# A change to a kernel

A Trainium2 kernel in raw Bass. Each change is traced through the code before it is run; then its result is given, and at the end why.

## The inputs

From the reference program:

~~~python
D_MODEL = 1024
BATCH = 1
SEQ = 1024
DEPTH = 2
N_MIXERS = 2
N_ATTN_LAYERS = (DEPTH + 1) // 2
N_MLSTM_LAYERS = DEPTH // 2
ATTN_HEADS = 16
ATTN_HEAD_DIM = D_MODEL // ATTN_HEADS
DILATION_PATTERNS = ((128, 1), (512, 4), (2048, 16))
N_GROUPS = len(DILATION_PATTERNS)
ATTN_GROUP_WIDTH = ATTN_HEADS * ATTN_HEAD_DIM
ATTN_IN_WIDTH = 3 * N_GROUPS * ATTN_GROUP_WIDTH
REL_BUCKETS = 32
REL_MAX_DISTANCE = 2048
MLSTM_HEADS = 4
MLSTM_V_DIM = D_MODEL // MLSTM_HEADS
MLSTM_QK_DIM = MLSTM_V_DIM // 2
MLSTM_CHUNK = 64
CONV_WIDTH = 4
MLSTM_QK_WIDTH = 2 * MLSTM_HEADS * MLSTM_QK_DIM
MLSTM_VW = MLSTM_HEADS * MLSTM_V_DIM
MLSTM_IN_WIDTH = MLSTM_QK_WIDTH + MLSTM_VW + D_MODEL + 2 * MLSTM_HEADS
D_FF = 4 * D_MODEL
EPS = 1e-6
kernel_name = "hybrid_dilated_attn_mlstm_trunk"
_drawn_inputs = setup_inputs
def setup_inputs(seed: int = 0) -> dict:
    key = jax.random.key(seed)
    ks = jax.random.split(key, 20)
    f32 = jnp.float32
    res_scale = (2.0 * DEPTH) ** -0.5
    nrm = lambda k, shape, sc: jax.random.normal(k, shape, f32) * sc
    f_bias = jnp.linspace(3.0, 6.0, MLSTM_HEADS, dtype=f32)
    gate_bias = jnp.concatenate([
        nrm(ks[9], (N_MLSTM_LAYERS, MLSTM_HEADS), 0.1),
        f_bias[None] + nrm(ks[10], (N_MLSTM_LAYERS, MLSTM_HEADS), 0.1)], axis=-1)
    return {
        "x": nrm(ks[0], (BATCH, SEQ, D_MODEL), 1.0),
        "mixer_norm": 1.0 + nrm(ks[1], (DEPTH, D_MODEL), 0.02),
        "mlp_norm": 1.0 + nrm(ks[2], (DEPTH, D_MODEL), 0.02),
        "rel_bias": nrm(ks[3], (REL_BUCKETS, N_GROUPS, ATTN_HEADS), 0.5),
        "attn_w_in": nrm(ks[4], (N_ATTN_LAYERS, D_MODEL, ATTN_IN_WIDTH), D_MODEL ** -0.5),
        "attn_q_gain": 1.0 + nrm(ks[5], (N_ATTN_LAYERS, N_GROUPS, ATTN_HEAD_DIM), 0.02),
        "attn_k_gain": 1.0 + nrm(ks[6], (N_ATTN_LAYERS, N_GROUPS, ATTN_HEAD_DIM), 0.02),
        "attn_w_out": nrm(ks[7], (N_ATTN_LAYERS, ATTN_GROUP_WIDTH, D_MODEL), ATTN_GROUP_WIDTH ** -0.5 * res_scale),
        "mlstm_w_in": nrm(ks[8], (N_MLSTM_LAYERS, D_MODEL, MLSTM_IN_WIDTH), D_MODEL ** -0.5),
        "mlstm_gate_bias": gate_bias,
        "mlstm_conv_w": nrm(ks[11], (N_MLSTM_LAYERS, CONV_WIDTH, MLSTM_QK_WIDTH), CONV_WIDTH ** -0.5),
        "mlstm_conv_b": nrm(ks[12], (N_MLSTM_LAYERS, MLSTM_QK_WIDTH), 0.02),
        "mlstm_out_gain": 1.0 + nrm(ks[13], (N_MLSTM_LAYERS, MLSTM_HEADS, MLSTM_V_DIM), 0.02),
        "mlstm_w_out": nrm(ks[14], (N_MLSTM_LAYERS, MLSTM_VW, D_MODEL), MLSTM_VW ** -0.5 * res_scale),
        "mlp_w_in": nrm(ks[15], (DEPTH, D_MODEL, D_FF), D_MODEL ** -0.5),
        "mlp_w_out": nrm(ks[16], (DEPTH, D_FF, D_MODEL), D_FF ** -0.5 * res_scale),
    }
def setup_inputs(seed=0):
    import zlib
    import numpy as np
    out = dict(_drawn_inputs(seed))
    spreads = {}
    factors = {'mixer_norm': 7.587,
     'mlp_norm': 3.364,
     'attn_q_gain': 8.0,
     'attn_k_gain': 8.0,
     'mlstm_conv_b': 200.0,
     'mlstm_out_gain': 186.36}
    for name, (base, spread) in spreads.items():
        noise = np.random.default_rng([zlib.crc32(name.encode()), seed]).standard_normal(out[name].shape)
        drawn = base * np.exp(spread * noise) if base else spread * noise
        out[name] = __import__('jax').numpy.asarray(drawn.astype(out[name].dtype))
    for name, factor in factors.items():
        out[name] = (out[name] * factor).astype(out[name].dtype)
    return out
~~~

## The kernel

This version passes the check below. Parts that the changes do not touch are left out, as marked.

~~~python
import math
from contextlib import ExitStack, contextmanager
import numpy as np
import concourse.bass as bass
from concourse import mybir
F32 = mybir.dt.float32
F32R = mybir.dt.float32r
ALU = mybir.AluOpType
ACT = mybir.ActivationFunctionType
AX = mybir.AxisListType
P = 128
DM = 1024
SEQ = 1024
KT = DM // P
TT = SEQ // P
HALF = 512
# ... lines 17 to 20 left out
HD = DM // HEADS
PAIRS = HEADS // 2
SECTIONS = PAIRS * NG
# ... lines 24 to 27 left out
MH = 4
DK = 128
DV = 256
CHUNKS = SEQ // P
# ... lines 32 to 48 left out
def split_matmul(pe, out, a_hi, a_lo, b_hi, b_lo, first, last):
    pe.matmul(out, a_hi, b_hi, start=first, stop=False)
    pe.matmul(out, a_hi, b_lo, start=False, stop=False)
    return pe.matmul(out, a_lo, b_hi, start=False, stop=last)
# ... lines 53 to 77 left out
def phase_semaphores(nc, prefix, earlier=()):
    made = list(earlier)
    def sem(name):
        made.append(nc.alloc_semaphore(name=prefix + name))
        return made[-1]
    yield sem
    nc.clear_and_free_semaphores(made)
    nc.all_engine_barrier()
# ... lines 86 to 92 left out
EARLY = KT // 2
# ... lines 94 to 96 left out
        sb = lambda n, s: ctx.enter_context(nc.sbuf_tensor(n, s, F32))
# ... lines 98 to 103 left out
        sb = lambda n, s, d=F32: ctx.enter_context(nc.sbuf_tensor(n, s, d, side="right"))
        self.w1 = sb("w1_hi", [P, KT, W3], F32R), sb("w1_lo", [P, KT, W3], F32R)
        self.raw = sb("raw", [P, 4, W3])
# ... lines 107 to 109 left out
        sb = lambda n, s, d: ctx.enter_context(nc.sbuf_tensor(n, s, d))
        self.w0 = sb("w0_hi", [P, KT, W3], F32R), sb("w0_lo", [P, KT, W3], F32R)
class FirstProjection:
    def __init__(self, nc, ctx, x_dram, xT, w_out, mlp_gain, mixer_gain):
        sb = lambda n, s, d=F32: ctx.enter_context(nc.sbuf_tensor(f"first_{n}", s, d))
        self.x_dram, self.xT, self.mlp_gain, self.mixer_gain = x_dram, xT, mlp_gain, mixer_gain
        self.sems = []
        self.stream = WeightStream(nc, ctx, self.sem_of(nc), "first", [w_out[n] for n in range(KT)])
        self.w7_hi, self.w7_lo = sb("w7_hi", [P, EARLY, P], F32R), sb("w7_lo", [P, EARLY, P], F32R)
        self.gain = sb("gain", [P, 2, KT])
        sb("gain_pad", [P, 112])
        self.w7_hi_done, self.w7_lo_done = self.sem_of(nc)("w7_hi_done"), self.sem_of(nc)("w7_lo_done")
    def sem_of(self, nc):
        def sem(name):
            self.sems.append(nc.alloc_semaphore(name="first_" + name))
            return self.sems[-1]
        return sem
    def load(self, sp, n):
        if 2 <= n < EARLY + 2:
            sp.wait_ge(self.w7_lo_done, n - 1)
        self.stream.load(sp, n)
    def high(self, act, n):
        raw = self.stream.raw[:, n % 2, (KT - 1) * P:KT * P]
        act.wait_ge(self.stream.raw_in[n % 2], 16 * (n // 2 + 1))
        act.copy(self.w7_hi[:, n, :], raw).then_inc(self.w7_hi_done, 1)
        act.copy(self.stream.hi[:, n % 2, :], self.stream.raw[:, n % 2, :]).then_inc(self.stream.hi_done, 1)
    def low(self, pool, n):
        raw = self.stream.raw[:, n % 2, (KT - 1) * P:KT * P]
        pool.wait_ge(self.w7_hi_done, n + 1)
        pool.tensor_tensor(self.w7_lo[:, n, :], raw, self.w7_hi[:, n, :].bitcast(F32), ALU.subtract).then_inc(self.w7_lo_done, 1)
        self.stream.low(pool, n)
def attention_phase(nc, ones, ident, buffers, first, banks, total, norm_gain, hT_hi, hT_lo, x_dram, x_rows, rel_bias, onehot, wqkv,
                    q_gain, k_gain, bias_dram, yT_dram):
    with ExitStack() as ctx:
        sb = lambda n, s, d=F32: ctx.enter_context(nc.sbuf_tensor(n, s, d))
        sem = ctx.enter_context(phase_semaphores(nc, "at_"))
        raw, sq, v_out = buffers.raw, buffers.sq, buffers.v_out
        w_hi, w_lo = (buffers.w0[0], buffers.w1[0]), (buffers.w0[1], buffers.w1[1])
# ... lines 148 to 184 left out
        part = sb("part", [64, NG, 2, 16])
        den = sb("den", [64, 2, 16])
        share = sb("share", [64, NG, 2, 16])
        ps_qk, ps_t, ps_s, ps_p, ps_o = banks[0:2], banks[3], banks[4:6], banks[6], banks[7]
        ps_bias = [ps_p, ps_o, ps_s[0]]
        stat_dram = nc.dram_tensor("stat_dram", [NG, 2, 2, SEQ], F32, kind="Internal").ap()
        v_dram = nc.dram_tensor("v_dram", [2, SEQ, P], F32, kind="Internal").ap()
# ... lines 192 to 198 left out
        squared, reduced, rs_done, qkn_done = sem("squared"), sem("reduced"), sem("rs_done"), sem("qkn_done")
# ... lines 200 to 217 left out
        y_in, y_hi_done, y_lo_done = [sem(f"y_in{k}") for k in range(KT - 1)], sem("y_hi_done"), sem("y_lo_done")
        piece_used, x_kept, gain_in = sem("piece_used"), sem("x_kept"), sem("gain_in")
        y_hi, y_lo = hT_hi, hT_lo
        block = ctx.enter_context(nc.Block())
# ... lines 222 to 383 left out
        def _(pe):
            def step(st, j):
                N = st
                T = TT * N + j
                U = T - TT
# ... lines 389 to 529 left out
        def _(act):
# ... lines 531 to 547 left out
            def step(st, j):
                N = st
                T = TT * N + j
                U = T - TT
# ... lines 552 to 655 left out
        def _(dve):
# ... lines 657 to 680 left out
            def step(st, j):
                N = st
                T = TT * N + j
                U = T - TT
# ... lines 685 to 845 left out
        def _(pool):
# ... lines 847 to 859 left out
            def step(st, j):
                N = st
                T = TT * N + j
                U = T - TT
# ... lines 864 to 882 left out
                if st == SECTIONS + 1 and j == 3:
                    first.low(pool, 2)
                if st == LAST_SUPER and j == 0:
                    first.low(pool, 3)
# ... lines 887 to 897 stand in the diff
        if n >= self.RAW:
            sp.wait_ge(self.lo_done, n - self.RAW + 1)
        sp.dma_start(self.raw[:, n % self.RAW, :], self.pieces[n]).then_inc(self.raw_in[n % self.RAW], 16)
    def high(self, act, n):
        if n >= len(self.pieces):
            return
        act.wait_ge(self.raw_in[n % self.RAW], 16 * (n // self.RAW + 1))
        if n >= self.begun + 2:
            done, value = self.done_at(n - 2)
            act.wait_ge(done, value)
        act.copy(self.hi[:, n % 2, :], self.raw[:, n % self.RAW, :]).then_inc(self.hi_done, 1)
    def low(self, pool, n):
        pool.wait_ge(self.hi_done, n + 1)
        pool.tensor_tensor(self.lo[:, n % 2, :], self.raw[:, n % self.RAW, :], self.hi[:, n % 2, :].bitcast(F32),
                           ALU.subtract).then_inc(self.lo_done, 1)
    def ready(self, pe, n):
        pe.wait_ge(self.lo_done, n + 1)
    def block(self, n, k):
        cols = slice(k * P, (k + 1) * P)
        return self.hi[:, n % 2, cols], self.lo[:, n % 2, cols]
    def row(self, n, kk):
        cols = slice(kk * HALF, (kk + 1) * HALF)
        return self.hi[:, n % 2, cols], self.lo[:, n % 2, cols]
CONV = 4
LINE_PAD = 24
PAD_COLS = SEQ + 56
QK_PIECES = 2 * MH
VO_CHUNKS = 4
VO_PIECES = 4 * VO_CHUNKS
VW = DV + 1
OG_SLOTS = 6
CELL_HOLD = 4480
CELL_SMALL_PAD = 192
def half_cols(half):
    return slice(half * HALF, (half + 1) * HALF)
class CellPlan:
    def __init__(self, nc, ctx):
        sb = lambda n, s, d=F32: ctx.enter_context(nc.sbuf_tensor(f"plan_{n}", s, d))
        per_head = lambda n, d=F32: sb(n, [P, CHUNKS, MH], d)
        self.a, self.inter, self.floor = per_head("a"), per_head("inter"), per_head("floor")
        self.decay, self.key_w = per_head("decay"), per_head("key_w")
        self.row_hi, self.row_lo = per_head("row_hi", F32R), per_head("row_lo", F32R)
# ... lines 940 to 946 stand in the diff
        self.qk, self.v1, self.gates, self.plan, self.og_dram = qk, v1, gates, plan, og_dram
        self.gate_w, self.gate_bias, self.conv_w, self.conv_b = gate_w, gate_bias, conv_w, conv_b
        self.sig = sb("sig", [P, 2, HALF])
        self.a_turned, self.run_turned, self.top_turned = (sb(n, [CH, P]) for n in ("a_turned", "run_turned", "top_turned"))
        self.size, self.low, self.log_f = per_head("size"), per_head("low"), per_head("log_f")
# ... lines 952 to 955 left out
        self.upto, self.below = sb("upto", [P, P]), sb("below", [P, P])
# ... lines 957 to 961 left out
        self.cw = sb("cw", [P, QK_PIECES, CONV])
# ... lines 963 to 977 stand in the diff
            self.junk = sb("junk", [P, DV])
            self.r_den, self.sums = sb("r_den", [P, 2, MH]), sb("sums", [P, 2, MH])
            self.rms, self.factor, self.minus_half = sb("rms", [P, MH]), sb("factor", [P, MH]), sb("minus_half", [P, MH])
            sb("small_pad", [P, CELL_SMALL_PAD])
            self.W = sb("W", [P, 2, MH, P])
# ... lines 983 to 991 stand in the diff
        self.kw = rstd[:].rearrange("p (c h s) -> p c h s", c=2, h=MH)
# ... lines 993 to 999 stand in the diff
        self.kw_done, self.within, self.from_state, self.grown = sem("mc_kw_done"), sem("mc_within"), sem("mc_from_state"), sem("mc_grown")
# ... lines 1001 to 1009 stand in the diff
            sp.dma_start(self.og[:, c % 2, :], self.og_dram[c]).then_inc(self.og_in[c % 2], 16)
    def gpsimd(self, pool, products_done, products):
# ... lines 1012 to 1027 left out
        for c in range(CHUNKS + 1):
            if c + 3 < CHUNKS:
                if c >= 2:
                    pool.wait_ge(self.y_done, MH * (c - 1))
# ... lines 1032 to 1037 stand in the diff
                    pool.wait_ge(self.factored, c - 1)
                pool.tensor_tensor(self.rms[:], self.sums[:, (c - 1) % 2], self.minus_half[:], ALU.pow).then_inc(self.root, 1)
    def scalar(self, act):
# ... lines 1041 to 1047 left out
        def carry(c, h):
# ... lines 1049 to 1052 left out
            act.activation(self.carried[:, n % 2, :], self.ps_st[n % 2][:, 0:VW], ACT.Copy,
                           scale=self.plan.inter[:, c, h:h + 1]).then_inc(self.carried_done, 1)
        def square_sum(c, h):
# ... lines 1056 to 1060 left out
                act.wait_ge(self.summed, MH * c + h)
            act.activation(self.junk[:], self.num[:, c % 3, h, 0:DV], ACT.Square, scale=self.r_den[:, c % 2, h:h + 1],
# ... lines 1063 to 1070 stand in the diff
        key_weights(0, range(MH))
        key_weights(1, range(MH))
        for c in range(CHUNKS):
# ... lines 1074 to 1086 left out
            if c + 2 < CHUNKS:
                key_weights(c + 2, range(2, MH))
            if c >= 1:
# ... lines 1090 to 1095 stand in the diff
            keep_y(c, 0)
            keep_y(c, 1)
    def vector(self, dve):
# ... lines 1099 to 1111 left out
        def head(c, h):
            n = MH * c + h
            dve.wait_ge(self.carried_done, n + 1)
            dve.wait_ge(self.within, n + 1)
            if c >= 3:
                dve.wait_ge(self.y_done, n - 3 * MH + 1)
            dve.tensor_tensor(self.num[:, c % 3, h, :], self.ps_in[n % 2][:, 0:VW], self.carried[:, n % 2, :], ALU.add)\
                .then_inc(self.num_done, 1)
            dve.wait_ge(self.grown, n + 1)
            if c >= 1:
                dve.wait_ge(self.state_done, n - MH + 1)
            dve.scalar_tensor_tensor(self.state[:, h, :], self.state[:, h, :], self.plan.decay[:, c, h:h + 1], self.ps_d[:, 0:VW],
                                     ALU.mult, ALU.add).then_inc(self.state_done, 1)
# ... lines 1125 to 1138 left out
        def factors(c):
# ... lines 1140 to 1142 left out
            dve.tensor_tensor(self.factor[:], self.r_den[:, c % 2], self.rms[:], ALU.mult).then_inc(self.factored, 1)
        def outputs(c, heads):
            dve.wait_ge(self.factored, c + 1)
            dve.wait_ge(self.og_in[c % 2], 16 * (c // 2 + 1))
            for h in heads:
                if c >= 1:
# ... lines 1149 to 1154 stand in the diff
            weigh_keys(c)
        for c in range(CHUNKS):
            head(c, 0)
            if c >= 2:
                factors(c - 2)
                outputs(c - 2, (0, 1))
            head(c, 1)
# ... lines 1162 to 1167 stand in the diff
                weigh_scores(c + 2)
            if c >= 1:
# ... lines 1170 to 1180 stand in the diff
            if c >= 2:
                pe.wait_ge(self.W_done, c)
# ... lines 1183 to 1185 left out
            pe.matmul(self.ps_row[c][:], self.plan.ones[:], flat(self.spread_lo[:, c % 2]), start=False, stop=True).then_inc(self.rows_mm, 1)
        def scores(c):
            cols = slice(c * P, (c + 1) * P)
# ... lines 1189 to 1192 left out
            for h in range(MH):
                mm = pe.matmul(self.ps_s[:, h * P:(h + 1) * P], self.qk[:, MH + h, cols], self.qk[:, h, cols], start=True, stop=True)
            mm.then_inc(self.scored, 1)
        def keys(c):
# ... lines 1197 to 1204 stand in the diff
        def head(c, h):
            n = MH * c + h
            if n >= 2:
                pe.wait_ge(self.carried_done, n - 1)
            if c >= 1:
                pe.wait_ge(self.state_done, n - MH + 1)
            pe.matmul(self.ps_st[n % 2][:, 0:VW], self.qk[:, h, c * P:(c + 1) * P], self.state[:, h, :], start=True, stop=True)\
                .then_inc(self.from_state, 1)
            pe.wait_ge(self.W_done, c + 1)
            if n >= 2:
                pe.wait_ge(self.num_done, n - 1)
            else:
                pe.wait_ge(self.E_done, MH * (n + 1))
            pe.matmul(self.ps_in[n % 2][:, 0:VW], self.W[:, c % 2, h, :], self.v1[:, c, h, :], start=True, stop=True).then_inc(self.within, 1)
            pe.wait_ge(self.kw_done, c + 1)
            if n >= 1:
                pe.wait_ge(self.state_done, n)
# ... lines 1222 to 1234 stand in the diff
        bank_read(1)
# ... lines 1236 to 1238 left out
        bank_read(3)
# ... lines 1240 to 1279 stand in the diff
            for q in range(2 * KT):
# ... lines 1281 to 1302 left out
        for key in order:
            user_before[key] = users.get(bank_of[key])
# ... lines 1305 to 1311 stand in the diff
            return read_place[key] + 1
        def piece_done(n):
# ... lines 1314 to 1321 left out
            if v % 4 == 3:
                return tile_mm, TT * (v // 4 + 1)
            return product, len(order) + 3 * (v // 4) + v % 4 + 1
        pieces = [w_out[n] for n in range(KT)]
# ... lines 1326 to 1350 stand in the diff
        if mixes:
            cell.begin(sem, banks, total, rstd)
        block = ctx.enter_context(nc.Block())
# ... lines 1354 to 1361 left out
        def wait_h(pe, stage, k, half):
            m = 2 * k + half
            pe.wait_ge(h_lo_done, 2 * KT * stage + (m if stage else outs.index(m)) + 1)
        @block.sync
        def _(sp):
            def store_gates(c):
# ... lines 1368 to 1381 stand in the diff
                    sp.dma_start(mix.cb[:], mix.conv_b).then_inc(small_in, 16)
                    sp.dma_start(mix.g_raw[:], mix.gate_w).then_inc(small_in, 16)
# ... lines 1384 to 1389 stand in the diff
                store_gates(VO_CHUNKS - 1)
                for i in range(OG_SLOTS):
                    sp.wait_ge(og_out[i], 16 * len(range(i, TT * VO_CHUNKS // 2, OG_SLOTS)))
                cell.sync(sp)
            if out_dram is not None:
                for m in range(2 * KT):
                    d, half = final_output(1, m)
                    sp.wait_ge(freed, read(final_key(1, m)))
                    sp.dma_start(out_dram[d][:, half_cols(half)], xT[:, d, half_cols(half)]).then_inc(stored, 16)
# ... lines 1399 to 1405 stand in the diff
                stream.low(pool, MIX0 + 1)
                pool.wait_ge(freed, read(("mlp", FCH - 1, 2 * KT - 1, 1)))
                pool.memset(mix.padded[:, :, 0:CONV - 1], 0.0).then_inc(zeroed, 1)
                pool.memset(mix.v1[:, :, :, DV:VW], 1.0).then_inc(zeroed, 1)
                pool.memset(mix.upto[:], 1.0).then_inc(const_set, 1)
                pool.memset(mix.below[:], 0.0).then_inc(const_set, 1)
# ... lines 1412 to 1425 left out
        def _(act):
            def final_tile(stage, m):
                d, half = final_output(stage, m)
                cols = half_cols(half)
                count = 2 * KT * stage + m
                act.wait_ge(freed, read(final_key(stage, m)))
                act.activation(hT_hi[:, d, cols], xT[:, d, cols], ACT.Copy, scale=gain[:, stage, d:d + 1]).then_inc(h_hi_done, 1)
                if count >= 2:
                    act.wait_ge(x_summed, count - 1)
                act.activation(squares[:, m % 2], xT[:, d, cols], ACT.Square).then_inc(x_squared, 1)
# ... lines 1436 to 1442 left out
            if begun:
                stream.high(act, EARLY)
                stream.high(act, EARLY + 1)
                for m, i in enumerate(outs):
                    if i > PROJECTED and i % 2 == 1:
# ... lines 1448 to 1467 stand in the diff
                        if half == 1 and n > MLP0:
                            stream.high(act, n + 2)
                        if q < KT:
                            m = 2 * KT * c + 2 * q + half
                            act.wait_ge(freed, read(("mlp", c, q, half)))
                            act.activation(hid_hi[:, q, half_cols(half)], positive[:, half, :], ACT.Square).then_inc(hid_hi_done, 1)
# ... lines 1474 to 1520 left out
        def _(dve):
# ... lines 1522 to 1543 left out
            def sum_tile(stage, m):
                d, half = final_output(stage, m)
                cols = half_cols(half)
# ... lines 1547 to 1549 left out
                dve.scalar_tensor_tensor(hT_lo[:, d, cols], xT[:, d, cols], gain[:, stage, d:d + 1],
                                         hT_hi[:, d, cols].bitcast(F32), ALU.mult, ALU.subtract).then_inc(h_lo_done, 1)
                dve.wait_ge(x_squared, count + 1)
                if d == 0:
                    dve.tensor_copy(total[:, cols], squares[:, m % 2]).then_inc(x_summed, 1)
                else:
# ... lines 1556 to 1566 stand in the diff
                if m >= 1:
                    sum_tile(0, m - 1)
            sum_tile(0, 2 * KT - 1)
            for c in range(FCH):
                for q in range(2 * KT):
                    if c == 0 and q == 0:
                        factors(0)
                    for half in range(2):
                        key = ("mlp", c, q, half)
                        cols = half_cols(half)
# ... lines 1577 to 1699 left out
            for m in range(TT * VO_CHUNKS // 2):
                c, t = divmod(m, TT)
                dve.wait_ge(tile_mm, m + 1)
# ... lines 1703 to 1708 stand in the diff
        def _(pe):
            def means(stage):
                pe.wait_ge(x_summed, 2 * KT * (stage + 1))
                for half in range(2):
                    key = ("mean", stage, half)
                    wait_bank(pe, key)
                    pe.matmul(bank(key)[:], ones[:], total[:, half_cols(half)], start=True, stop=True).then_inc(product, 1)
                if stage == 1:
                    key = ("mean", 1, 2)
                    wait_bank(pe, key)
                    for t in range(TT):
# ... lines 1720 to 1725 stand in the diff
                if begun and i < PROJECTED:
# ... lines 1727 to 1738 stand in the diff
            for c in range(FCH):
# ... lines 1740 to 1841 left out
def trunk(nc, xT_in, x_rows, mixer_gain, mlp_gain, rel_bias, onehot, wqkv, q_gain, k_gain, attn_wo, qk_pieces, vo_pieces,
# ... lines 1843 to 1845 left out
    og_dram = nc.dram_tensor("og_dram", [TT, P, DM], F32, kind="Internal").ap()
    with ExitStack() as ctx:
        ones = ctx.enter_context(nc.sbuf_tensor("ones", [P, P], F32))
        ident = ctx.enter_context(nc.sbuf_tensor("ident", [P, P], F32))
        ctx.enter_context(nc.sbuf_tensor("line_pad", [P, LINE_PAD], F32, side="right"))
        total = ctx.enter_context(nc.sbuf_tensor("total", [P, SEQ], F32, side="right"))
# ... lines 1852 to 1854 left out
        xT = ctx.enter_context(nc.sbuf_tensor("xT", [P, KT, SEQ], F32, side="right"))
        with ExitStack() as cell:
            gates = cell.enter_context(nc.sbuf_tensor("mlstm_gates", [P, TT, 2 * MH], F32))
            with ExitStack() as early:
# ... lines 1859 to 1870 stand in the diff
                banks = [dense.enter_context(nc.psum_tensor(n, [P, HALF], F32))
                         for n in ("ps_qk0", "ps_qk1", "ps_free", "ps_t", "ps_s0", "ps_s1", "ps_p", "ps_o")]
                attention_phase(nc, ones, ident, buffers, first, banks, total, mixer_gain[0], hid[0], hid[1], xT_in, x_rows, rel_bias, onehot,
                                wqkv, q_gain, k_gain, bias_dram, yT_dram)
# ... lines 1875 to 1890 stand in the diff
           mlstm_gate_bias, mlstm_conv_w, mlstm_conv_b, mlstm_out_gain, mlstm_w_out, mlp_w_in, mlp_w_out):
# ... lines 1892 to 1894 left out
    lay = np.ascontiguousarray
    w_in = mlstm_w_in[0]
    per_tile = lambda v: lay(v.reshape(-1, KT, P).transpose(0, 2, 1))
    arrays = {
# ... lines 1899 to 1901 left out
        "mlp_gain": per_tile(mlp_norm),
# ... lines 1903 to 1908 left out
        "qk_pieces": stationary_pieces(w_in[:, :DM]),
        "vo_pieces": lay(w_in[:, DM:3 * DM].reshape(4, 2, P, VO_CHUNKS, HALF).transpose(3, 0, 2, 1, 4)).reshape(VO_PIECES, P, DM),
        "gate_w": lay(w_in[:, 3 * DM:].reshape(KT, P, 2 * MH).transpose(1, 0, 2)),
# ... lines 1912 to 1918 stand in the diff
    }
# ... lines 1920 to 1926 left out
~~~

## The check

Each version is built for the chip and then run in the instruction-level simulator with its race detector on. The run must end, and the outputs must be finite and agree with the reference within bounds. A version can fail by a data race, a semaphore race, a deadlock, NaN or inf, wrong values, a read of memory that it has not written, or a refusal by the build. The simulator fills memory that was never written with NaN and refuses most reads of bytes that still belong to an earlier tile.

## Change 1, to the kernel above

~~~diff
--- before.py
+++ after.py
@@ -887,11 +887,11 @@
             run_supersteps(step)
 class WeightStream:
     RAW = 2
-    def __init__(self, nc, ctx, sem, name, pieces, done_at=None, begun=0):
-        self.pieces, self.done_at, self.begun = pieces, done_at, begun
-        self.raw = ctx.enter_context(nc.sbuf_tensor(f"{name}_raw", [P, self.RAW, DM], F32))
-        self.hi = ctx.enter_context(nc.sbuf_tensor(f"{name}_w_hi", [P, 2, DM], F32R))
-        self.lo = ctx.enter_context(nc.sbuf_tensor(f"{name}_w_lo", [P, 2, DM], F32R))
+    def __init__(self, nc, ctx, sem, name, pieces, side="left"):
+        self.pieces, self.done_at, self.begun = pieces, None, 0
+        self.raw = ctx.enter_context(nc.sbuf_tensor(f"{name}_raw", [P, self.RAW, DM], F32, side=side))
+        self.hi = ctx.enter_context(nc.sbuf_tensor(f"{name}_w_hi", [P, 2, DM], F32R, side=side))
+        self.lo = ctx.enter_context(nc.sbuf_tensor(f"{name}_w_lo", [P, 2, DM], F32R, side=side))
         self.raw_in = [sem(f"raw_in{i}") for i in range(self.RAW)]
         self.hi_done, self.lo_done = sem("w_hi_done"), sem("w_lo_done")
     def load(self, sp, n):
@@ -940,7 +940,7 @@
         self.mask = sb("mask", [P, MH, P], F32R)
         self.ones, self.ident = sb("ones", [P, P], F32R), sb("ident", [P, P], F32R)
 class Mixer:
-    def __init__(self, nc, ctx, qk, v1, gates, plan, og_dram, gate_w, gate_bias, conv_w, conv_b):
+    def __init__(self, nc, ctx, qk, v1, gates, plan, og_dram, gate_w, gate_bias, conv_w, conv_b, out_gain):
         sb = lambda n, s, d=F32: ctx.enter_context(nc.sbuf_tensor(f"mi_{n}", s, d))
         per_head = lambda n: sb(n, [P, CHUNKS, MH])
         CH = CHUNKS * MH
@@ -963,15 +963,49 @@
         self.cb = sb("cb", [P, QK_PIECES])
         self.rcol = sb("rcol", [P, TT])
         self.gT = self.sig[0:2 * MH].rearrange("p a c -> p (a c)")
+        self.out_gain = out_gain
         self.og_slot = [self.sig[:, i, :] for i in range(2)]
         self.og_slot += [self.padded[:, i // 2, (i % 2) * HALF:(i % 2 + 1) * HALF] for i in range(4)]
         sb("pad", [P, 80])
+class SecondProjection:
+    SKIPPED = (0, 2)
+    def __init__(self, nc, w_out, mlp_gain):
+        self.mlp_gain = mlp_gain
+        self.sems = []
+        with ExitStack() as below:
+            right = lambda n, s, d=F32: below.enter_context(nc.sbuf_tensor(f"second_{n}", s, d, side="right"))
+            self.rstd = right("rstd", [P, SEQ])
+            self.hid_lo = right("hid_lo", [P, KT, SEQ], F32R)
+            right("hold", [P, 2 * (SEQ - KT)])
+            self.gain = right("gain", [P, 2, KT])
+            self.stream = WeightStream(nc, below, self.sem_of(nc), "second", [w_out[n] for n in range(KT)], "right")
+        with ExitStack() as below:
+            left = lambda n, s, d=F32: below.enter_context(nc.sbuf_tensor(f"second_{n}", s, d))
+            self.hid_hi = left("hid_hi", [P, KT, SEQ], F32R)
+            self.hT_hi, self.hT_lo = left("hT_hi", [P, KT, SEQ], F32R), left("hT_lo", [P, KT, SEQ], F32R)
+            self.positive, self.squared = left("positive", [P, 2, HALF]), left("squared", [P, HALF])
+            self.squares = left("squares", [P, 2, HALF])
+        self.hid = self.hid_hi, self.hid_lo, self.positive, self.squared, self.squares
+        self.product, self.gain_in = self.sem_of(nc)("product"), self.sem_of(nc)("gain_in")
+    def sem_of(self, nc):
+        def sem(name):
+            self.sems.append(nc.alloc_semaphore(name="second_" + name))
+            return self.sems[-1]
+        return sem
+    def load_gain(self, sp):
+        sp.dma_start(self.gain[:, 0, :], self.mlp_gain).then_inc(self.gain_in, 16)
+    def project(self, pe, out, n, ks):
+        for k in ks:
+            w_hi, w_lo = self.stream.block(n, k)
+            mm = split_matmul(pe, out[:], w_hi, w_lo, self.hid_hi[:, k, 0:HALF], self.hid_lo[:, k, 0:HALF], k == 0, k == KT - 1)
+        return mm
 class MlstmCell:
-    def __init__(self, nc, ident, plan, qk, v1, og_dram):
-        self.ident, self.plan, self.qk, self.v1, self.og_dram = ident, plan, qk, v1, og_dram
+    def __init__(self, nc, ident, plan, qk, v1, og_dram, second):
+        self.ident, self.plan, self.qk, self.v1, self.og_dram, self.second = ident, plan, qk, v1, og_dram, second
         with ExitStack() as below:
             sb = lambda n, s, d=F32: below.enter_context(nc.sbuf_tensor(f"mc_{n}", s, d))
-            sb("hold", [P, CELL_HOLD])
+            sb("hold", [P, CELL_HOLD - 2 * DM])
+            self.og = sb("og", [P, 2, DM])
             self.spread_hi, self.spread_lo = sb("spread_hi", [P, 2, MH, P], F32R), sb("spread_lo", [P, 2, MH, P], F32R)
             self.num = sb("num", [P, 3, MH, VW])
             self.carried = sb("carried", [P, 2, VW])
@@ -983,9 +1017,7 @@
             self.y = sb("y", [P, DM])
         with ExitStack() as below:
             sb = lambda n, s: below.enter_context(nc.sbuf_tensor(f"mc_{n}", s, F32, side="right"))
-            sb("right_hold", [P, SEQ])
-            self.yT = sb("yT", [P, KT, SEQ])
-            self.og = sb("og", [P, 2, DM])
+            sb("right_hold", [P, (KT + 1) * SEQ])
             self.state = sb("state", [P, MH, VW])
     def begin(self, sem, banks, total, rstd):
         self.E = total[:].rearrange("p (c h s) -> p c h s", c=2, h=MH)
@@ -993,7 +1025,6 @@
         self.ps_in, self.ps_s, self.ps_k, self.ps_w = [banks[0], banks[3]], banks[1], banks[2], banks[4]
         self.ps_st, self.ps_d = [banks[5], banks[6]], banks[7]
         self.ps_row = [self.ps_in[0], self.ps_in[1]] + [self.ps_s] * (CHUNKS - 2)
-        self.ps_y = [self.ps_w, self.ps_k]
         self.og_in = [sem(f"mc_og_in{i}") for i in range(2)]
         self.built, self.spread_done, self.rows_mm = sem("mc_built"), sem("mc_spread_done"), sem("mc_rows_mm")
         self.E_done, self.scored, self.k_turned, self.W_done = sem("mc_E_done"), sem("mc_scored"), sem("mc_k_turned"), sem("mc_W_done")
@@ -1001,9 +1032,18 @@
         self.carried_done, self.num_done, self.state_done = sem("mc_carried_done"), sem("mc_num_done"), sem("mc_state_done")
         self.den_step, self.meaned, self.factored = sem("mc_den_step"), sem("mc_meaned"), sem("mc_factored")
         self.table, self.summed, self.root = sem("mc_table"), sem("mc_summed"), sem("mc_root")
-        self.y_done, self.y_turned, self.y_kept = sem("mc_y_done"), sem("mc_y_turned"), sem("mc_y_kept")
+        self.y_done, self.y_turned, self.y_kept, self.y_split = sem("mc_y_done"), sem("mc_y_turned"), sem("mc_y_kept"), sem("mc_y_split")
+    def ps_y(self, c, part):
+        return self.ps_k if part and c >= CHUNKS - 2 else self.ps_w
     def sync(self, sp):
         for c in range(CHUNKS):
+            if c == 2:
+                self.second.stream.load(sp, 0)
+                self.second.stream.load(sp, 1)
+                self.second.load_gain(sp)
+            if c == 5:
+                self.second.stream.load(sp, 2)
+                self.second.stream.load(sp, 3)
             if c >= 2:
                 sp.wait_ge(self.og_in[c % 2], 16 * (c // 2))
                 sp.wait_ge(self.y_done, MH * (c - 1))
@@ -1032,6 +1072,8 @@
                 else:
                     pool.wait_ge(self.num_done, MH * c + 2)
                 spread(c + 3)
+            if c < 2:
+                self.second.stream.low(pool, c)
             if c >= 1:
                 pool.wait_ge(self.meaned, c)
                 if c >= 2:
@@ -1063,8 +1105,8 @@
                            accum_out=self.sums[:, c % 2, h:h + 1]).then_inc(self.summed, 1)
         def keep_y(c, part):
             act.wait_ge(self.y_turned, 2 * c + part + 1)
-            act.copy(self.yT[:, 4 * part:4 * part + 4, c * P:(c + 1) * P],
-                     self.ps_y[part][:].rearrange("p (k t) -> p k t", k=4)).then_inc(self.y_kept, 1)
+            act.copy(self.second.hid_hi[:, 4 * part:4 * part + 4, c * P:(c + 1) * P],
+                     self.ps_y(c, part)[:].rearrange("p (k t) -> p k t", k=4)).then_inc(self.y_kept, 1)
         act.activation(self.junk[:, 0:1], self.plan.inter[:, 0, 0:1], ACT.Exp).then_inc(self.table, 1)
         act.wait_ge(self.table, 1)
         act.wait_ge(self.built, 3)
@@ -1090,6 +1132,8 @@
                 square_sum(c - 1, 3)
             if c >= 2:
                 keep_y(c - 2, 1)
+            else:
+                self.second.stream.high(act, c)
         for h in range(MH):
             square_sum(CHUNKS - 1, h)
         for c in range(CHUNKS - 2, CHUNKS):
@@ -1149,6 +1193,11 @@
                     dve.wait_ge(self.y_turned, 2 * c - 1 + h // 2)
                 dve.scalar_tensor_tensor(self.y[:, h * DV:(h + 1) * DV], self.num[:, c % 3, h, 0:DV], self.factor[:, h:h + 1],
                                          self.og[:, c % 2, h * DV:(h + 1) * DV], ALU.mult, ALU.mult).then_inc(self.y_done, 1)
+        def split_y(c, part):
+            dve.wait_ge(self.y_kept, 2 * c + part + 1)
+            rows, cols = slice(4 * part, 4 * part + 4), slice(c * P, (c + 1) * P)
+            dve.tensor_tensor(self.second.hid_lo[:, rows, cols], self.ps_y(c, part)[:].rearrange("p (k t) -> p k t", k=4),
+                              self.second.hid_hi[:, rows, cols].bitcast(F32), ALU.subtract).then_inc(self.y_split, 1)
         dve.wait_ge(self.built, 3)
         for c in range(2):
             weigh_scores(c)
@@ -1162,6 +1211,8 @@
             if c >= 2:
                 outputs(c - 2, (2, 3))
             head(c, 2)
+            if c >= 2:
+                split_y(c - 2, 0)
             head(c, 3)
             denominators(c)
             if c + 2 < CHUNKS:
@@ -1170,11 +1221,16 @@
                 mean_squares(c - 1)
             if c + 2 < CHUNKS:
                 weigh_keys(c + 2)
+            if c >= 2:
+                split_y(c - 2, 1)
         factors(CHUNKS - 2)
         outputs(CHUNKS - 2, range(MH))
         mean_squares(CHUNKS - 1)
         factors(CHUNKS - 1)
         outputs(CHUNKS - 1, range(MH))
+        for c in range(CHUNKS - 2, CHUNKS):
+            split_y(c, 0)
+            split_y(c, 1)
     def tensor(self, pe, bank_read):
         def rows(c):
             pe.wait_ge(self.spread_done, c + 1)
@@ -1197,8 +1253,6 @@
             cols = slice(c * P, (c + 1) * P)
             if c >= 1:
                 pe.wait_ge(self.kw_done, c)
-            if c >= 4:
-                pe.wait_ge(self.y_kept, 2 * (c - 4) + 2)
             for h in range(MH):
                 mm = pe.transpose(self.ps_k[:, h * P:(h + 1) * P], self.qk[:, MH + h, cols], self.ident[:])
             mm.then_inc(self.k_turned, 1)
@@ -1222,13 +1276,15 @@
             pe.matmul(self.ps_d[:, 0:VW], self.kw[:, c % 2, h, :], self.v1[:, c, h, :], start=True, stop=True).then_inc(self.grown, 1)
         def turn_y(c, part):
             pe.wait_ge(self.y_done, MH * c + 2 * part + 2)
-            if part == 1:
-                pe.wait_ge(self.kw_done, min(c + 4, CHUNKS))
-            if c:
-                pe.wait_ge(self.y_kept, 2 * (c - 1) + part + 1)
+            if part and c == CHUNKS - 2:
+                pe.wait_ge(self.kw_done, CHUNKS)
+            elif part and c == CHUNKS - 1:
+                pe.wait_ge(self.y_split, 2 * c)
+            elif c or part:
+                pe.wait_ge(self.y_split, 2 * c + part - (c == CHUNKS - 1))
             for j in range(4):
                 f = 4 * part + j
-                mm = pe.transpose(self.ps_y[part][:, j * P:(j + 1) * P], self.y[:, f * P:(f + 1) * P], self.ident[:])
+                mm = pe.transpose(self.ps_y(c, part)[:, j * P:(j + 1) * P], self.y[:, f * P:(f + 1) * P], self.ident[:])
             mm.then_inc(self.y_turned, 1)
         bank_read(0)
         rows(0)
@@ -1240,40 +1296,51 @@
         rows(1)
         pe.wait_ge(self.built, 3)
         bank_read(7)
-        for c in range(CHUNKS + 2):
+        for c in range(CHUNKS):
             if c + 1 < CHUNKS:
                 scores(c + 1)
                 keys(c + 1)
-            if c < CHUNKS:
-                head(c, 0)
+            head(c, 0)
             if c + 2 < CHUNKS:
                 rows(c + 2)
-            if c < CHUNKS:
-                head(c, 1)
+            head(c, 1)
             if c >= 2:
                 turn_y(c - 2, 0)
-            if c < CHUNKS:
-                head(c, 2)
-                head(c, 3)
+            head(c, 2)
+            head(c, 3)
             if c >= 2:
                 turn_y(c - 2, 1)
+        second = self.second
+        pe.wait_ge(self.y_split, CHUNKS)
+        second.stream.ready(pe, 0)
+        pe.wait_ge(self.W_done, CHUNKS)
+        second.project(pe, self.ps_s, 0, range(KT)).then_inc(second.product, 1)
+        turn_y(CHUNKS - 2, 0)
+        turn_y(CHUNKS - 2, 1)
+        second.stream.ready(pe, 1)
+        pe.wait_ge(self.num_done, MH * CHUNKS)
+        second.project(pe, self.ps_in[0], 1, range(KT // 2))
+        turn_y(CHUNKS - 1, 0)
+        turn_y(CHUNKS - 1, 1)
+        second.project(pe, self.ps_in[0], 1, range(KT // 2, KT)).then_inc(second.product, 1)
 def hidden_buffers(nc, ctx, name):
     sb = lambda n, s, d=F32: ctx.enter_context(nc.sbuf_tensor(f"{name}_{n}", s, d))
     return (sb("hid_hi", [P, KT, SEQ], F32R), sb("hid_lo", [P, KT, SEQ], F32R), sb("positive", [P, 2, HALF]),
             sb("squared", [P, HALF]), sb("squares", [P, 2, HALF]))
-def dense_block(nc, name, xT, total, rstd, ones, ident, hT_hi, hT_lo, hid, w_out, yT, first, banks, y_gain,
+def dense_block(nc, name, xT, total, rstd, ones, ident, hT_hi, hT_lo, hid, w_out, first, second, banks,
                 w1, w2, mlp_gain, vo_qk_pieces, mix, cell, out_dram):
     with ExitStack() as ctx:
         sb = lambda n, s, d=F32: ctx.enter_context(nc.sbuf_tensor(f"{name}_{n}", s, d))
         begun = first is not None
-        sem = ctx.enter_context(phase_semaphores(nc, f"{name}_", first.sems if begun else ()))
+        lead = first if begun else second
+        sem = ctx.enter_context(phase_semaphores(nc, f"{name}_", lead.sems))
         mixes = mix is not None
         plan = mix.plan if mixes else None
         CH = CHUNKS * MH
         flat = lambda t: t[:].rearrange("p c h -> p (c h)")
         MLP0 = KT
         MIX0 = KT + 2 * KT * FCH
-        outs = (0, 1, 2, 3, 8, 4, 9, 5, 10, 6, 11, 7, 12, 13, 14, 15) if begun else tuple(range(2 * KT))
+        outs = (0, 1, 2, 3, 8, 4, 9, 5, 10, 6, 11, 7, 12, 13, 14, 15) if begun else (0, 2, 1, 3) + tuple(range(4, 2 * KT))
         order = [("out", i // 2, i % 2) for i in outs]
         reads = list(order)
         for c in range(FCH):
@@ -1305,7 +1372,8 @@
             users[bank_of[key]] = key
         read_place = {key: i for i, key in enumerate(reads)}
         last_key = order[-1]
-        product, freed, tile_mm = sem("product"), sem("freed"), sem("tile_mm")
+        product = sem("product") if begun else second.product
+        freed, tile_mm = sem("freed"), sem("tile_mm")
         def produced(key):
             return place[key] + 1
         def read(key):
@@ -1326,25 +1394,20 @@
         pieces += [w1[c, q] if q < KT else w2[c, q - KT] for c in range(FCH) for q in range(2 * KT)]
         pieces += vo_qk_pieces
         hid_hi, hid_lo, positive, squared, squares = hid
+        stream, gain, ps = lead.stream, lead.gain, banks
+        stream.pieces, stream.done_at = pieces, piece_done
         if begun:
-            stream, gain, ps = first.stream, first.gain, banks
-            stream.pieces, stream.done_at, stream.begun = pieces, piece_done, EARLY
-        else:
-            stream = WeightStream(nc, ctx, sem, name, pieces, piece_done)
-            gain = sb("gain", [P, 2, KT])
-            y_gain_sb = sb("y_gain", [P, KT])
-            ps = [ctx.enter_context(nc.psum_tensor(f"{name}_ps{i}", [P, HALF], F32)) for i in range(8)]
+            stream.begun = EARLY
+        gain_in = sem("gain_in") if begun else second.gain_in
         def bank(key):
             return ps[bank_of[key]]
-        gain_in = sem("gain_in")
-        y_hi_done, y_lo_done = sem("y_hi_done"), sem("y_lo_done")
         x_squared, x_summed, h_hi_done, h_lo_done = sem("x_squared"), sem("x_summed"), sem("h_hi_done"), sem("h_lo_done")
         root_done, rstd_done = sem("root_done"), sem("rstd_done")
         hid_squared, hid_hi_done, hid_lo_done = sem("hid_squared"), sem("hid_hi_done"), sem("hid_lo_done")
         stored = sem("stored")
         small_in, zeroed, g_hi_done, g_lo_done = sem("small_in"), sem("zeroed"), sem("g_hi_done"), sem("g_lo_done")
         conved, silu_done, q_scaled = sem("conved"), sem("silu_done"), sem("q_scaled")
-        v_done, sig_done = sem("v_done"), sem("sig_done")
+        v_done, sig_done, out_gain_in, gained = sem("v_done"), sem("sig_done"), sem("out_gain_in"), sem("gained")
         const_set, gate_size, gate_lut, log_f_done = sem("const_set"), sem("gate_size"), sem("gate_lut"), sem("log_f_done")
         a_done, run_done, chain, plan_ready, plan_exps = sem("a_done"), sem("run_done"), sem("chain"), sem("plan_ready"), sem("plan_exps")
         og_out = [sem(f"og_out{i}") for i in range(OG_SLOTS)] if mixes else None
@@ -1368,14 +1431,9 @@
                 for t in range(TT):
                     m = TT * (c - VO_CHUNKS // 2) + t
                     slot = m % OG_SLOTS
-                    sp.wait_ge(sig_done, m + 1)
+                    sp.wait_ge(gained, m + 1)
                     sp.dma_start(mix.og_dram[t, :, half_cols(c - VO_CHUNKS // 2)], mix.og_slot[slot]).then_inc(og_out[slot], 16)
-            if not begun:
-                stream.load(sp, 0)
-                sp.dma_start(gain[:, 0, :], mlp_gain).then_inc(gain_in, 16)
-                sp.dma_start(y_gain_sb[:], y_gain).then_inc(gain_in, 16)
-                stream.load(sp, 1)
-            for n in range(EARLY + 2 if begun else 2, len(pieces)):
+            for n in range(EARLY + 2 if begun else 4, len(pieces)):
                 if mixes and n == MIX0 - 2:
                     sp.wait_ge(product, produced(("mlp", FCH - 1, KT - 1, 1)))
                     sp.dma_start(mix.cw[:], mix.conv_w).then_inc(small_in, 16)
@@ -1384,6 +1442,9 @@
                     sp.dma_start(mix.gb[:], mix.gate_bias.to_broadcast([P, 2 * MH])).then_inc(small_in, 16)
                 stream.load(sp, n)
                 v = n - MIX0 - QK_PIECES
+                if v == 2:
+                    sp.wait_ge(silu_done, 1)
+                    sp.dma_start(cell.y[:], mix.out_gain.to_broadcast([P, DM])).then_inc(out_gain_in, 16)
                 if v % 4 == 1 and VO_CHUNKS // 2 < v // 4 < VO_CHUNKS:
                     store_gates(v // 4 - 1)
             if mixes:
@@ -1399,7 +1460,7 @@
                 sp.wait_ge(stored, 16 * 2 * KT)
         @block.gpsimd
         def _(pool):
-            for n in range(EARLY if begun else 0, MIX0):
+            for n in range(EARLY if begun else 2, MIX0):
                 stream.low(pool, n)
             if mixes:
                 stream.low(pool, MIX0)
@@ -1448,20 +1509,15 @@
                         stream.high(act, i // 2 + 2)
                     final_tile(0, m)
             else:
-                stream.high(act, 0)
-                act.wait_ge(gain_in, 32)
-                for k in range(KT):
-                    act.activation(hid_hi[:, k, :], yT[:, k, :], ACT.Copy, scale=y_gain_sb[:, k:k + 1]).then_inc(y_hi_done, 1)
-                for n in range(KT):
-                    stream.high(act, n + 1)
-                    for half in range(2):
-                        final_tile(0, 2 * n + half)
+                act.wait_ge(gain_in, 16)
+                for m, i in enumerate(outs):
+                    if i % 2 == 1:
+                        stream.high(act, i // 2 + 2)
+                    final_tile(0, m)
             for c in range(FCH):
                 for q in range(2 * KT):
                     n = MLP0 + 2 * KT * c + q
                     if c == 0 and q == 0:
-                        if not begun:
-                            stream.high(act, n + 1)
                         roots(0)
                         stream.high(act, n + 2)
                     for half in range(2):
@@ -1556,11 +1612,7 @@
                     dve.wait_ge(x_summed, count if again else count - 1)
                     dve.tensor_tensor(total[:, cols], total[:, cols], squares[:, m % 2], ALU.add).then_inc(x_summed, 1)
             if not begun:
-                dve.wait_ge(gain_in, 32)
-                for k in range(KT):
-                    dve.wait_ge(y_hi_done, k + 1)
-                    dve.scalar_tensor_tensor(hid_lo[:, k, :], yT[:, k, :], y_gain_sb[:, k:k + 1], hid_hi[:, k, :].bitcast(F32),
-                                             ALU.mult, ALU.subtract).then_inc(y_lo_done, 1)
+                dve.wait_ge(gain_in, 16)
             for m in range(2 * KT):
                 d, half = final_output(0, m)
                 add_to_x(("out", d, half), d, half, None)
@@ -1703,6 +1755,11 @@
                 dve.tensor_scalar(mix.v1[:, t, 2 * c:2 * c + 2, 0:DV], ps[t][:].rearrange("p (h d) -> p h d", d=DV),
                                   mix.rcol[:, t:t + 1], None, ALU.mult).then_inc(v_done, 1)
             dve.wait_ge(v_done, TT * VO_CHUNKS // 2)
+            dve.wait_ge(out_gain_in, 16)
+            for m in range(TT * VO_CHUNKS // 2):
+                slot = mix.og_slot[m % OG_SLOTS]
+                dve.wait_ge(sig_done, m + 1)
+                dve.tensor_tensor(slot, slot, cell.y[:, half_cols(m // TT)], ALU.mult).then_inc(gained, 1)
             dve.wait_ge(plan_exps, 4)
             cell.vector(dve)
         @block.tensor
@@ -1720,6 +1777,8 @@
                         mm = pe.matmul(bank(key)[:, t:t + 1], total[:, t * P:(t + 1) * P], ones[:, 0:1], start=True, stop=True)
                     mm.then_inc(product, 1)
             for i in outs:
+                if not begun and i in second.SKIPPED:
+                    continue
                 n, half = divmod(i, 2)
                 key = ("out", n, half)
                 cols = half_cols(half)
@@ -1727,12 +1786,10 @@
                     mm = split_matmul(pe, bank(key)[:], first.w7_hi[:, n, :], first.w7_lo[:, n, :],
                                       hid_hi[:, KT - 1, cols], hid_lo[:, KT - 1, cols], False, True)
                 else:
-                    if half == 0:
+                    if half == 0 or not begun:
                         stream.ready(pe, n)
                     wait_bank(pe, key)
                     for k in range(KT):
-                        if not begun and i == 0:
-                            pe.wait_ge(y_lo_done, k + 1)
                         w_hi, w_lo = stream.block(n, k)
                         mm = split_matmul(pe, bank(key)[:], w_hi, w_lo, hid_hi[:, k, cols], hid_lo[:, k, cols], k == 0, k == KT - 1)
                 mm.then_inc(product, 1)
@@ -1859,12 +1916,13 @@
                 hid = hidden_buffers(nc, early, "first")
             with ExitStack() as below:
                 buffers.below_first(nc, below)
+            second = SecondProjection(nc, mlstm_wo, mlp_gain[1])
             qk = cell.enter_context(nc.sbuf_tensor("mlstm_qk", [P, QK_PIECES, SEQ], F32))
             v1 = cell.enter_context(nc.sbuf_tensor("mlstm_v1", [P, TT, MH, VW], F32))
             plan = CellPlan(nc, cell)
             with ExitStack() as dense:
-                mlstm = MlstmCell(nc, ident, plan, qk, v1, og_dram)
-                mix = Mixer(nc, dense, qk, v1, gates, plan, og_dram, gate_w, gate_bias, conv_w, conv_b)
+                mlstm = MlstmCell(nc, ident, plan, qk, v1, og_dram, second)
+                mix = Mixer(nc, dense, qk, v1, gates, plan, og_dram, gate_w, gate_bias, conv_w, conv_b, out_gain)
                 with ExitStack() as below:
                     buffers.below_stream(nc, below)
                 first = FirstProjection(nc, dense, xT_in, xT, attn_wo, mlp_gain[0], mixer_gain[1])
@@ -1875,16 +1933,12 @@
                 rstd = dense.enter_context(nc.sbuf_tensor("first_rstd", [P, SEQ], F32, side="right"))
                 hT_lo = dense.enter_context(nc.sbuf_tensor("first_hT_lo", [P, KT, SEQ], F32R, side="right"))
                 hT_hi = dense.enter_context(nc.sbuf_tensor("first_hT_hi", [P, KT, SEQ], F32R, side="right"))
-                dense_block(nc, "first", xT, total, rstd, ones, ident, hT_hi, hT_lo, hid, attn_wo, None, first, banks, None,
+                dense_block(nc, "first", xT, total, rstd, ones, ident, hT_hi, hT_lo, hid, attn_wo, first, None, banks,
                             w1[0], w2[0], mlp_gain[0],
                             [qk_pieces[n] for n in range(QK_PIECES)] + [vo_pieces[n] for n in range(VO_PIECES)], mix, mlstm, None)
-        hT_lo = ctx.enter_context(nc.sbuf_tensor("second_hT_lo", [P, KT, SEQ], F32R, side="right"))
-        hT_hi = ctx.enter_context(nc.sbuf_tensor("second_hT_hi", [P, KT, SEQ], F32R, side="right"))
-        rstd = ctx.enter_context(nc.sbuf_tensor("second_rstd", [P, SEQ], F32, side="right"))
-        ctx.enter_context(nc.sbuf_tensor("second_lead", [P, 64], F32))
-        hid = hidden_buffers(nc, ctx, "second")
-        dense_block(nc, "second", xT, total, rstd, ones, ident, hT_hi, hT_lo, hid, mlstm_wo, mlstm.yT, None, None, out_gain,
-                    w1[1], w2[1], mlp_gain[1], [], None, None, out)
+                banks = [mlstm.ps_s, mlstm.ps_st[0], mlstm.ps_in[0], mlstm.ps_st[1], mlstm.ps_in[1], mlstm.ps_k, mlstm.ps_w, mlstm.ps_d]
+                dense_block(nc, "second", xT, total, second.rstd, ones, ident, second.hT_hi, second.hT_lo, second.hid, mlstm_wo, None, second,
+                            banks, w1[1], w2[1], mlp_gain[1], [], None, None, out)
 def stationary_pieces(w):
     return np.ascontiguousarray(w.reshape(KT, P, KT, P).transpose(2, 1, 0, 3)).reshape(KT, P, DM)
 def kernel(x, mixer_norm, mlp_norm, rel_bias, attn_w_in, attn_q_gain, attn_k_gain, attn_w_out, mlstm_w_in,
@@ -1912,7 +1966,7 @@
         "gate_bias": lay(mlstm_gate_bias),
         "conv_w": lay(mlstm_conv_w[0].reshape(CONV, KT, P).transpose(2, 1, 0)),
         "conv_b": lay(mlstm_conv_b[0].reshape(KT, P).T),
-        "out_gain": lay(mlstm_out_gain[0].reshape(KT, P).T),
+        "out_gain": lay(mlstm_out_gain.reshape(1, DM)),
         "mlstm_wo": stationary_pieces(mlstm_w_out[0]),
         "w1": lay(mlp_w_in.reshape(depth, KT, P, FCH, KT, P).transpose(0, 3, 4, 2, 1, 5)).reshape(depth, FCH, KT, P, DM),
         "w2": lay(mlp_w_out.reshape(depth, FCH, KT, P, KT, P).transpose(0, 1, 4, 3, 2, 5)).reshape(depth, FCH, KT, P, DM),
~~~

### Trace

1. Hunks in order.
- `WeightStream` gains `side`; `done_at` and `begun` are set later.
- `Mixer` keeps `out_gain`. `SecondProjection` adds right and left overlays, its own stream, `product` and `gain_in`.
- `MlstmCell`: `og` moves left, into the tail of `hold`; `yT` goes.
- `ps_y` becomes a function, with new semaphore `y_split`.
- `sync` loads second pieces 0 to 3 and the gain; Pool gets `low(0)` and `low(1)`, ACT gets `high(0)` and `high(1)`.
- `keep_y` writes `second.hid_hi`; `split_y` writes `hid_lo`.
- The PE tail projects outputs 0 and 2 into `ps_s` and `ps_in[0]`.
- `dense_block` takes `second`: `outs` starts 0, 2, 1, 3. The output gain moves to the sigmoid tiles through `cell.y` and `gained`. The second block reuses the cell's banks.
- The host lays `out_gain` out as [1, 1024].

2. Left overlay. The first left allocation in `SecondProjection` is `hid_hi`, 8·1024·4 = 32768 B. That stack is released, and `qk` (also 32768 B) takes the same start. Does `keep_y(c, part)` overwrite live queries or keys? It writes `hid_hi[:, 4*part:4*part+4, c*P:(c+1)*P]`, which is `qk` rows 0..7 of chunk c only. The cell's PE readers of chunk c are `scores(c)`, `keys(c)` and `head(c, h)`. All precede `turn_y(c, 0)` on the PE queue, being issued by iteration c against c+2. The Trainium skill's TensorE page says matmuls complete in program order, and `keep_y` waits `y_turned`. The write lands on spent columns.

3. Right overlay. Second: rstd 4096 + hid_lo 32768 + hold 2·1016·4 = 8128 + gain 64 + stream 24576 = 69632 B. First: rstd 4096 + hT_lo 32768 + hT_hi 32768 = 69632 B. Thus `hid_lo` is the first `hT_lo`, and gain and stream lie in the tail of `hT_hi`. `right_hold` is 36864 B, and `state` (4·257·4 = 4112 B) fits inside the 8128 B hold. Can the stream load hit a live `hT_hi`? `cell.sync` runs after every `og_out` wait; those stores follow `gained`, hence every sigmoid tile, hence the last gate product. Ordered.

4. `og` moves to hold bytes 9728..17920, over the mixer's buffers. The `padded` slots there are released by `og_out`. The plan's scratch layout and the ACT place of `plan_exps` are left out; no printed line shows a reader after the last store.

5. `cell.y` as gain holder. Offsets after the plan, counted without alignment padding: hold 17920, spreads to 26112, num to 38448, carried to 40504, junk to 41528, small buffers and pad to 42408, W to 46504, y to 50600. The first stream starts at the mixer's end and is 24576 B long, so y clears it if the mixer is under 21928 B; its printed members sum to far less, the rest being left out. Projection weights and gain are spent once `silu_done` is 1, since silu needs the products, which need all of hT. Top end, again without padding: 1280 + 65664 + 3968 + 50600 = 121512 B; the right stack takes 96 + 4096 + 32768 + 69632 = 106592 B. Their sum is 228104 against 229376 B active. The builder's exact ceiling and any unseen allocation remain unshown.

6. Could `sp.wait_ge(silu_done, 1)` hang? Piece MIX0+10 is loaded before it. That load needed `lo_done` for MIX0+9 − 1, so several query and key pieces have already been used. Only a silu placed behind a high of MIX0+11 would cycle. ACT's order there is left out.

7. `gained`: DVE waits `v_done` 16 and `out_gain_in` 16, then tile m after `sig_done` m+1, and SP stores after `gained` m+1. ACT reuses a slot after `og_out`. V tiles come first on DVE, so tile 6's slot is released by the store of tile 0 without a loop. The column half `m // TT` equals the stored half `c - 2`. The flat index h·256+d matches `mlstm_out_gain.reshape(1, DM)`.

8. Bank `ps_w` now holds both halves. `turn_y(0,0)` has no split wait; (0,1) waits `y_split` 1; (1,0) waits 2; (5,1) waits 11; (6,0) waits 12. (6,1) goes to `ps_k` after `kw_done` 8. (7,0) waits 13, the split of (6,0); (7,1) waits 14, the split of (6,1). `split_y` waits `y_kept`, so ACT and DVE never read the bank together; the PSUM page makes that an error. The removed `y_kept` wait in `keys` guarded `ps_k`, which holds no y until keys(7) has been consumed.

9. Deadlock in a middle trip, c = 4. DVE: head(4,2), `split_y(2,0)`, head(4,3). The split needs keep_y(2,0), which needs turn_y(2,0), which PE issues after head(4,1); that needs `y_done` 10 from outputs(2,(0,1)), already issued. If ACT's keep stands after carry(4,3), that carry needs only head(4,3)'s first matmul, whose predecessors ask for DVE work up to head(4,1). No cycle. At the trip's end split_y(2,1) needs turn_y(2,1): `y_split` 5, given by split_y(2,0).

10. Tail. project 0 waits `y_split` 8 (chunks 0..3, exactly columns 0:512) and `W_done` 8, which frees `ps_s`. DVE's outputs(7) needs `y_turned` 13 and 14, and PE gives both before turn_y(7,0). split_y(6,0) follows outputs(7) and its keep follows the chunk 7 square sums. turn_y(7,0) then gets 13. project 1 accumulates in `ps_in[0]` after `num_done` 32; the intervening transposes use other banks, so its written bits survive.

11. Second stream. SP issues loads 0, 1 before its c = 2 `y_done` wait, so ACT's `high(0)` and `high(1)` cannot block on output. load 2 needs `lo_done` 1, load 3 needs 2, both from Pool at c = 0, 1. In the next block loads resume at 4, lows at 2, highs at 2. `high(2)` comes with i = 1; piece 0 is finished by product 3, given by outputs 0 and 2 (skipped, already counted) and then i = 1. The gain wait 32 falls to 16 for the single remaining load.

12. Do outputs 0 and 2 land where the second block reads? The new list puts `ps_s` at index 0 and `ps_in[0]` at 2. That agrees with a bank numbered by output and not by position in `outs`; `bank_of` is left out. Product counts 1 and 2 match positions 0 and 1. In `sum_tile` consecutive equal halves occur (0, 2), and `count if again` covers that case; the earlier order had 8, 4.

13. Operand rules. `split_y` reads one PSUM tensor and one SBUF tensor. ACT writes F32R into SBUF. Pool reads only SBUF. These are legal.

14. Weighing. No printed line breaks an order or starves a wait. The riskiest access is `keep_y` over `qk`, closed by `act.wait_ge(self.y_turned, 2 * c + part + 1)`. Doubt stays with `bank_of`, the mixer layout under `og` and `y`, and ACT's silu order, all unseen. The forecast is a pass.

Verdict before the run: it passes the check (chance of passing: 73 in 100).

### Result

The version passed the check. It also gave the right result on a Trainium2 chip.

## Why change 1 passed

A near version failed with a data race:

~~~text
RaceCondition: Single-core race (core 0)
WRITE(mc_y) without proper synchronization with prior op WRITE(second_gain) that updates second_gain_in to 16, but this WRITE only waited on second_gain_in >= 0. The prior op is SDMA packets on HWDGE queue of SP (qSPDynamicHW) engines 0,1,2,3,4,5,6,7,8,9,10,11,12,13,14,15 (#785 on engine 0).
Prior Instruction I-22424 :  SP DMACopy out=[dt.float32@second_gain_set:[[16, 128], [1, 8]]] in=[dt.float32@in_mlp_gain_set+1024:[[8, 128], [1, 8]]] queue=qSPDynamicHW mode=Copy oob_is_err=True cce_op=AluOpType.bypass single_packet=False ant_dge_precooked=True  update:S[second_gain_in]+=16
[cut]
~~~

From that version to this one:

~~~diff
--- before.py
+++ after.py
@@ -928,5 +928,4 @@
 OG_SLOTS = 6
 CELL_HOLD = 4480
-SECOND_GAP = 1920
 CELL_SMALL_PAD = 192
 def half_cols(half):
@@ -978,5 +977,6 @@
             self.rstd = right("rstd", [P, SEQ])
             self.hid_lo = right("hid_lo", [P, KT, SEQ], F32R)
-            right("hold", [P, 2 * SEQ])
+            right("hold", [P, 2 * (SEQ - KT)])
+            self.gain = right("gain", [P, 2, KT])
             self.stream = WeightStream(nc, below, self.sem_of(nc), "second", [w_out[n] for n in range(KT)], "right")
         with ExitStack() as below:
@@ -986,6 +986,4 @@
             self.positive, self.squared = left("positive", [P, 2, HALF]), left("squared", [P, HALF])
             self.squares = left("squares", [P, 2, HALF])
-            left("gap", [P, SECOND_GAP])
-            self.gain = left("gain", [P, 2, KT])
         self.hid = self.hid_hi, self.hid_lo, self.positive, self.squared, self.squares
         self.product, self.gain_in = self.sem_of(nc)("product"), self.sem_of(nc)("gain_in")
~~~

The change overlays `SecondProjection`'s tiles on memory the cell is still using. The small `gain` tile could most easily break it, because `load_gain` writes it at `c == 2` of `sync`, while the cell still produces `y`.

The near version put it on the left stack. From the start shared with `qk`, the left tiles take 108544 B and the 1920-word gap 7680 B, so `gain` begins at 116224. `mc_y` begins after `qk`, `v1` and the plan (69632 B) plus 46504 B, at 116136, and ends at 120232. So, counted without alignment padding, `gain` lay 88 B into `y`. The message names both writers' tiles: `WRITE(mc_y)` waited on `second_gain_in >= 0`. The part shown, which is cut, does not print the `mc_y` instruction; likely it is the `outputs` write, which has no wait on that semaphore.

Here `right("hold", [P, 2 * (SEQ - KT)])` is followed by `gain` on the right, at 44992 to 45056 of that overlay. `state` ends at 40976 and the stream starts at 45056, so no cell buffer shares those bytes. The old owner is the first block's `hT_hi`; `cell.sync(sp)` follows the `og_out` waits, hence `gained`, hence the last gate product.

The deciding rule comes from the message: a DMA write and a later write to the same bytes need proper synchronization, such as a wait on that DMA's semaphore. The DMA page likewise gives completion only by the semaphore.

The trace in hindsight. The forecast was right. Step 3 decided it: it put `gain` and the stream in the tail of the first `hT_hi`, kept `state` inside the 8128 B hold, and ordered the loads through `og_out` and `gained`. Step 5's byte list gives the `y` range the near version hit.

Steps 4, 5, 6, 7 and 12 leaned on left-out lines: the mixer layout, ACT's silu and slot order, `bank_of` and `again`. The pass settles those for the simulator. It does not show that the build accepts the 228104 B total of step 5 as one sum: the cell's left tiles are released before the first block's right tiles are allocated, so the pass shows only that no collision of the two was reported. The SBUF page puts usable space at about 208 KiB. Step 14 called `keep_y` over `qk` the riskiest access; the near run showed the gain's placement was the one that had broken.

To carry over. When a next phase's tile is preloaded into overlaid SBUF while the current phase runs, add up its byte range from the shared stack start and compare it with every buffer the current phase still reads or writes, the smallest tiles included.
